# A change to a kernel

A Trainium2 kernel in raw Bass. Each change is traced through the code before it is run; then its result is given, and at the end why.

## The inputs

From the reference program:

~~~python
D_MODEL = 1024
BATCH = 1
SEQ = 512
DEPTH = 2
N_A = DEPTH // 2
N_B = DEPTH - N_A
N_VRES = max(N_A - 1, 0)
HEAD_DIM = 64
N_HEADS = D_MODEL // HEAD_DIM
D_FF = 4 * D_MODEL
DECAY_LORA = 64
AAA_LORA = 64
MV_LORA = 32
GATE_LORA = 160
Q_BLOCK = 128
N_MOD = 6
NORM_EPS = 1e-6
GN_EPS = 64e-5
L2_EPS = 1e-12
CTX_LEN = 256
GRID_W = 64
N_MIXERS = 2
EXPAND = 2
D_INNER = EXPAND * D_MODEL
MLSTM_HEADS = 4
MLSTM_HEAD_DIM = D_INNER // MLSTM_HEADS
CHUNK = 64
CONV_K = 3
FOURIER_GROUPS = 8
FOURIER_GROUP_DIM = D_INNER // FOURIER_GROUPS
N_MLSTM_LAYERS = (DEPTH + 1) // 2
N_FOURIER_LAYERS = DEPTH // 2
LAST_MLSTM = ((DEPTH - 1) // N_MIXERS) * N_MIXERS
EPS = 1e-6
H = MLSTM_HEADS
DH = MLSTM_HEAD_DIM
_drawn_inputs = setup_inputs
def setup_inputs(seed=0):
    out = dict(first_inputs(seed))
    for name, value in second_inputs(seed + 1).items():
        if name != "x":
            out[name + "_2"] = value
    return out
def setup_inputs(seed=0):
    import zlib
    import numpy as np
    out = dict(_drawn_inputs(seed))
    spreads = {}
    factors = {'rw_w1': 8.0,
     'rw_w2': 8.0,
     'rw_kk': 3.925,
     'rw_ka': 3.745,
     'rw_lnw': 4.175,
     'rw_lnb': 6.234,
     'kv_norm_g': 8.0,
     'kv_mod_b': 8.0,
     'kv_kg': 8.0,
     'fx_qg': 8.0,
     'm_conv_b_2': 2.97,
     'm_b_i_2': 8.0}
    for name, (base, spread) in spreads.items():
        noise = np.random.default_rng([zlib.crc32(name.encode()), seed]).standard_normal(out[name].shape)
        drawn = base * np.exp(spread * noise) if base else spread * noise
        out[name] = __import__('jax').numpy.asarray(drawn.astype(out[name].dtype))
    for name, factor in factors.items():
        out[name] = (out[name] * factor).astype(out[name].dtype)
    return out
~~~

## The kernel

This version passes the check below. Parts that the changes do not touch are left out, as marked.

~~~python
from contextlib import ExitStack
import numpy as np
import concourse.bass as bass
from concourse import mybir
F32 = mybir.dt.float32
F32R = mybir.dt.float32r
ACT = mybir.ActivationFunctionType
ALU = mybir.AluOpType
AX = mybir.AxisListType
ds = bass.ds
P = 128
T = 512
D = 1024
KT = D // P
TX = 256
TA = TX + T
NF = 4 * D // P
E2 = 2048
ET = E2 // P
# ... lines 20 to 25 stand in the diff
LAGGED = (*(f"{n}{j}" for n in ("kk_squared", "kk_summed", "scale_used", "centred", "bonus_used", "y_summed")
            for j in range(2)), "scale_spread",
          *(f"acc_free{b}" for b in range(NACC)), "mat_by_act", "mat_by_dve", "mid_ready", "qk_sum", "qk_sum",
          "o_gated", "gt_used0", "gt_used1", "gt_used2", "gt_used3")
HALF = 0.6065306597126334
NORM_EPS, GN_EPS = 1e-6, 64e-5
def cols(v):
    return np.ascontiguousarray(np.asarray(v).reshape(-1, P).T)
def blocks(w, width=256, kt=8):
    w = np.asarray(w)
    rows, n = w.shape
    b = w.reshape(rows // (P * kt), kt, P, n // width, width).transpose(3, 0, 2, 1, 4)
    b = b.reshape(-1, P, kt * width)
    out = np.zeros((b.shape[0], P, BLK), w.dtype)
    out[:, :, :kt * width] = b
    return out
# ... lines 42 to 45 left out
def stream(x):
    def mlp(i):
        up, down = x["mlp_up"][i], x["mlp_down"][i]
# ... lines 49 to 84 left out
    for h in range(4):
        c, after = slice(512 * h, 512 * (h + 1)), slice(512 * (h + 1), 512 * (h + 2))
# ... lines 87 to 93 left out
        g[:, :, :12 * P] = gate.reshape(1, P, -1)
        if h < 3:
            seq.append(("split", f"xm{h + 1}", blocks(w_in[:, after])))
        seq += [("split", f"q{h}", blocks(x["m_w_q_2"][0, h], 512, 4)),
                ("split", f"k{h}", blocks(x["m_w_k_2"][0, h], 512, 4)),
                ("raw", f"gate{h}", g)]
    f_in = x["f_w_in_2"][0]
    seq += [("split", "o", blocks(w_in[:, E2:2 * E2])),
# ... lines 102 to 109 stand in the diff
    for i in range(2):
        v[f"nmix{i}"] = cols(x["norm_mix_g"][i])
        v[f"nmlp{i}"] = cols(x["norm_mlp_g"][i])
        v[f"modb{i}"] = cols(x["mod_b"][i])
        v[f"adab{i}"] = cols(x["b_ada_2"][i])
        v[f"n2{i}"] = cols(x["norm_g_2"][i])
    v["c"] = cols(x["c"])
    v["c3"] = np.stack([cols(x["c"]), cols(x["c_2"]), cols(x["c_ctx_2"])], 1).reshape(P, -1)
# ... lines 118 to 136 left out
def constants():
# ... lines 138 to 143 left out
    up, upi = same * (i[:, None] < i[None]), same * (i[:, None] <= i[None])
    c["mrec"] = np.concatenate([up, upi], 1)
    c["m16"] = i[:, None] // 16 == i[None] // 16
    c["mlow16"] = c["m16"] * (i[:, None] > i[None])
    c["keep"] = np.tile(np.arange(T) % CH != 0, (P, 1))
    c["causal"] = np.where(i[None] <= i[:, None], 0.0, -1e30)
    c["fwd"] = (i[:, None] <= i[None]) * 1.0
    c["rev"] = (i[:, None] >= i[None]) * 1.0
    c["epsn"] = np.full((P, 1), NORM_EPS)
# ... lines 153 to 164 stand in the diff
    vec, con = vectors(x), constants()
    ch, tok = dft_tables()
    arrays = {
        "wst": np.concatenate([b for _, _, b in seq]),
        "vec": np.concatenate(list(vec.values()), 1),
        "con": np.concatenate(list(con.values()), 1),
        "xT": np.ascontiguousarray(np.asarray(x["x"])[0].T.reshape(KT, P, T).transpose(1, 0, 2)),
        "cT": np.ascontiguousarray(np.asarray(x["ctx_2"])[0].T.reshape(KT, P, TX).transpose(1, 0, 2)),
# ... lines 173 to 176 left out
    for table, parts in ((vat, vec), (cat, con)):
        at = 0
# ... lines 179 to 188 left out
class Engine:
    def __init__(self, book, name):
        self.book, self.name, self.latest = book, name, None
        self.made, self.took = {}, {}
    def up(self, sem):
        self.made[sem] = self.made.get(sem, 0) + 1
        self.latest = sem
        return sem, 1
    def up16(self, sem):
        self.made[sem] = self.made.get(sem, 0) + 16
        self.latest = sem
        return sem, 16
    def used(self, sem):
        return sem, self.book.base.get(sem, 0) + self.took[sem]
    def skip(self, sem, k):
        self.took[sem] = self.took.get(sem, 0) + k
    def last(self):
        return self.latest, self.book.base.get(self.latest, 0) + self.made[self.latest]
    def need(self, sem, k=1):
        self.took[sem] = self.took.get(sem, 0) + k
        return sem, self.book.base.get(sem, 0) + self.took[sem]
    def again(self, sem):
        n = self.took.get(sem, 0)
# ... lines 212 to 214 left out
        return [(sem, self.book.base.get(sem, 0) + n)]
    def loop(self, e, n, body):
        made, took, latest = dict(self.made), dict(self.took), self.latest
        body(Dry(), 0)
        dm = {s: v - made.get(s, 0) for s, v in self.made.items()}
        dt = {s: v - took.get(s, 0) for s, v in self.took.items()}
        def at(start, step, i):
            return {s: start.get(s, 0) + (i * step[s] if step[s] else 0) for s in step}
        self.latest = latest
        with e.Fori(0, n) as i:
# ... lines 225 to 249 stand in the diff
        ring_at = (nc.sbuf_base + 31) // 32 * 32
        fixed("split_ring", [P, 2 * SPL * BLK])
        whi, wlo = (nc.alloc_sbuf_tensor_at(n, [P, SPL, BLK], F32R, offset=ring_at + 4 * j * SPL * BLK)
                    for j, n in enumerate(("whi", "wlo")))
        scaled = nc.alloc_sbuf_tensor_at("scaled", [P, KT, 256], F32, offset=ring_at)
        csum = nc.alloc_sbuf_tensor_at("csum", [P, COND_TURN, 2, 256], F32, offset=ring_at + 4 * BLK)
        vec = fixed("vec_sb", [P, A["vec"].shape[1]])
        con = fixed("con_sb", [P, A["con"].shape[1]])
# ... lines 258 to 270 left out
        def tiles(name, at, n=None, dt=F32, shape=None):
            shape = shape or [P, n, T]
            words = int(np.prod(shape[1:]))
            assert at * T + words <= NT * T, (name, at, words, NT)
            if name not in named:
                named[name] = nc.alloc_sbuf_tensor_at(name, shape, dt, offset=off0 + at * 2048)
            return named[name]
        ps = ctx.enter_context(nc.psum_tensor("ps", [P, 8, 512], F32))
        def V(name, i=None, n=1):
            at, width = vat[name]
            return vec[:, at:at + width] if i is None else vec[:, at + i:at + i + n]
        def C(name):
            at, width = cat[name]
# ... lines 284 to 286 left out
        seqno, firsts, n_split, n_raw = [], {}, 0, 0
# ... lines 288 to 301 left out
        def settle(e):
            e.nop(nofuse=True)
        def load_weights(sp, upto):
            upto = min(upto, len(raws))
            while sent["dma"] < upto:
                r = sent["dma"]
                if r < RAW:
                    sp.dma_start(wraw[:, r], A["wst"][r]).then_inc(w_full[r], 16)
# ... lines 310 to 330 left out
        def split_weights(pool, upto):
            upto = min(upto, n_split)
            while sent["pool"] < upto:
# ... lines 334 to 340 left out
                def one(k, i):
# ... lines 342 to 347 left out
                    pool.tensor_tensor(wlo[:, s], wraw[:, f], whi[:, s].bitcast(F32),
                                       ALU.subtract).then_inc(w_split, 1)
# ... lines 350 to 366 left out
        acc_ready = sem("acc_ready")
        acc_free = [sem(f"acc_free{b}") for b in range(NACC)]
        turn = {"acc": 0}
        def block_of(e, q, i, xhi, xlo, nk, width, tokens=((0, T),), k0=0, first=True, final=True, m0=0, mn=None,
# ... lines 371 to 376 left out
            for m in range(width // P if mn is None else mn):
                for a, (t0, nt) in enumerate(tokens):
# ... lines 379 to 397 left out
                    if final:
                        o.then_inc(*PE.up(acc_ready))
        def tokens_of(e, q, i, xhi, xlo, nk=8, width=256):
# ... lines 401 to 404 left out
            for t in range(T // P):
# ... lines 406 to 416 left out
                o.then_inc(*PE.up(acc_ready))
# ... lines 418 to 421 left out
        def bank():
            b = turn["evac"] % NACC
            turn["evac"] += 1
            return b
        sq, rms, nt = (tiles(n, 24 + 2 * j, 2) for j, n in enumerate(("sq", "rms", "nt")))
        hh, hl = tiles("hh", 8, KT, F32R), tiles("hl", 16, KT, F32R)
# ... lines 428 to 443 left out
        def norm_dve(e, src, gain, shift=None, n=T, hi=None, lo=None, plain=None):
# ... lines 445 to 455 left out
            def low(k):
                e.wait_ge(*VE.need(sem("rounded")))
                e.scalar_tensor_tensor(lo(k), nt[:, k % 2, :n], shift(k), hi(k).bitcast(F32), ALU.add,
                                       ALU.subtract).then_inc(*VE.up(sem("x_ready")))
            for k in range(KT):
                if k >= 2 and not plain:
                    e.wait_ge(*VE.last())
                to = plain(k) if plain and shift is None else nt[:, k % 2, :n]
# ... lines 464 to 495 left out
        x_sb = tiles("x", 0, KT)
        phase_start()
        with nc.Block() as block:
            @block.sync
            def _(sp):
                sp.dma_start(vec[:], A["vec"]).then_inc(*SP.up16(sem("vec_loaded")))
                sp.dma_start(con[:], A["con"]).then_inc(*SP.up16(sem("con_loaded")))
                sp.dma_start(x_sb[:], A["xT"]).then_inc(*SP.up16(sem("x_loaded")))
                load_weights(sp, ahead("mod0")[0])
                sp.wait_ge(sem("vec_loaded"), 16)
                sp.wait_ge(sem("con_loaded"), 16)
                sp.wait_ge(sem("x_loaded"), 16)
            @block.gpsimd
            def _(pool):
                for k, name in enumerate(LAGGED):
                    pool.memset(started[:, k:k + 1], 0.0).then_inc(*GP.up(sem(name)))
                split_weights(pool, ahead("mod0")[1])
            @block.scalar
            def _(act):
                act.wait_ge(*AC.need(sem("vec_loaded"), 16))
                act.activation(cact[:], V("c"), ACT.Silu).then_inc(*AC.up(sem("cond")))
                act.activation(cact3[:].rearrange("p c k -> p (c k)"), V("c3"),
                               ACT.Silu).then_inc(*AC.up(sem("cond")))
            @block.tensor
            def _(pe):
                pe.wait_ge(*PE.need(sem("cond"), 2))
                cond_blocks(pe, "mod0", cact[:].rearrange("p (k c) -> p k c", c=1), 1, ps[:, 7, :])
            @block.vector
            def _(dve):
                dve.wait_ge(w_cond, firsts["mod0"][1] + 8)
                dve.wait_ge(*VE.need(sem("vec_loaded"), 16))
                dve.tensor_tensor(mod[0][:, :16], ps[:, 7, :16], V("modb0", 0, 16), ALU.add).then_inc(*VE.up(sem("dve")))
# ... lines 528 to 531 left out
            def _(dve):
                dve.memset(hpad[:, :, 0:1], 0.0).then_inc(*VE.up(sem("dve")))
                gains(dve, 0, V("nmix0"), mod[0][:, 8:16])
                norm_dve(dve, lambda k: x_sb[:, k], lambda k: coef[:, 0, k:k + 1], lambda k: mod[0][:, k:k + 1],
                         plain=lambda k: hpad[:, k, 1:])
            @block.scalar
            def _(act):
                norm_act(act, lambda k: x_sb[:, k], 7)
            @block.tensor
            def _(pe):
                norm_pe(pe, 7)
# ... lines 543 to 551 left out
        with nc.Block() as block:
            names = ("wr", "w1", "a1", "wk", "wv", "w2a2", "g1")
            @block.sync
            def _(sp):
                load_weights(sp, ahead(*names)[0])
            @block.gpsimd
            def _(pool):
                split_weights(pool, ahead(*names)[1])
# ... lines 560 to 576 left out
            def _(dve):
                def mixing(j, buf, done):
                    if done:
                        dve.wait_ge(*VE.need(acc_ready, done))
                    for k in range(KT + 1):
                        if k < KT:
                            dve.tensor_tensor(dif[:, k % 2], hpad[:, k, :T], hpad[:, k, 1:],
                                              ALU.subtract).then_inc(*VE.up(sem("dve")))
# ... lines 585 to 587 left out
                        if k:
                            dve.wait_ge(*VE.need(sem("mix_high")))
                            dve.tensor_tensor(buf[1][:, k - 1], mix[:, (k - 1) % 2], buf[0][:, k - 1].bitcast(F32),
                                              ALU.subtract).then_inc(*VE.up(sem("mix_ready")))
                def hidden_low(x, lo, hi):
                    dve.wait_ge(*VE.need(sem("hid_high")))
                    dve.tensor_tensor(lo, x, hi.bitcast(F32), ALU.subtract).then_inc(*VE.up(sem("hid_ready")))
# ... lines 595 to 606 left out
            def _(act):
                def high(buf, tiles_=range(KT)):
                    for k in tiles_:
                        act.wait_ge(*AC.need(sem("mixed")))
                        act.activation(buf[0][:, k], mix[:, k % 2], ACT.Copy).then_inc(*AC.up(sem("mix_high")))
                def read_out(dst, func, bias=0.0, rows=slice(0, P)):
                    b = bank()
                    act.wait_ge(*AC.need(acc_ready))
                    act.activation(dst, ps[rows, b], func, bias=bias).then_inc(*AC.up(acc_free[b]))
                def hidden(x, func, hi, rows=slice(0, P)):
                    read_out(x, func, rows=rows)
                    act.wait_ge(*AC.last())
                    act.activation(hi, x, ACT.Copy).then_inc(*AC.up(sem("hid_high")))
# ... lines 620 to 642 left out
        def work(name, n=1, shape=None):
            at = [next(w) for _ in range(n)]
# ... lines 645 to 679 left out
        with nc.Block() as block:
            @block.sync
            def _(sp):
                load_weights(sp, ahead("ada0c")[0])
# ... lines 684 to 710 left out
            def _(pe):
                n_act, n_dve = WKV_ACT, WKV_DVE
                def turn_of(e, i):
                    ready, last, made = {}, {}, {"a": 0, "v": 0}
                    seen, wanted = {"a": 0, "v": 0}, []
                    def wait_for_wanted():
                        for to, s, tot in (("a", ev_a, n_act), ("v", ev_v, n_dve)):
                            latest = max([n for t, n in wanted if t == to] + [0])
                            if latest > seen[to]:
                                e.wait_ge(s, book.base.get(s, 0) + i * tot + latest)
# ... lines 721 to 988 left out
            def _(dve):
                chain = sem("dve")
                at = vat["pair"][0]
# ... lines 992 to 1144 left out
        def one_of(buf, i):
            return buf[:, ds(i, 1)].rearrange("p a t -> p (a t)")
# ... lines 1147 to 1160 left out
            def _(sp):
                load_weights(sp, ahead(*names)[0])
            @block.gpsimd
            def _(pool):
                split_weights(pool, ahead(*names)[1])
            @block.tensor
            def _(pe):
                block_of(pe, firsts["g2"][1], 0, sgh, sgl, 2, D)
                pe.wait_ge(*PE.need(sem("x_ready"), KT))
                linear(pe, "wo", hh, hl)
            @block.scalar
            def _(act):
                for k in range(KT):
                    act.wait_ge(*AC.need(acc_free[k % NACC]))
                    act.activation(hh[:, k], yg[:, k % 2], ACT.Copy).then_inc(*AC.up(sem("rounded")))
                act.dma_start(x_sb[:], A["xT"]).then_inc(*AC.up16(sem("x_again")))
# ... lines 1177 to 1212 left out
                def _(dve):
                    norm_dve(dve, lambda k: x_sb[:, k], lambda k: coef[:, gain_no, k:k + 1],
                             lambda k: shift[:, k:k + 1], hi=lambda k: hh[:, k], lo=lambda k: hl[:, k])
                @block.scalar
                def _(act):
                    norm_act(act, lambda k: x_sb[:, k], 7, lambda k: shift[:, k:k + 1], hi=lambda k: hh[:, k])
                @block.tensor
                def _(pe):
                    norm_pe(pe, 7)
# ... lines 1222 to 1224 left out
        def mlp_phase(layer):
            order = [("up", 0), ("up", 1), ("down", 0), ("up", 2), ("down", 1), ("up", 3), ("down", 2), ("down", 3)]
# ... lines 1227 to 1230 left out
                def _(sp):
                    load_weights(sp, ahead(*names)[0])
                @block.gpsimd
                def _(pool):
                    split_weights(pool, ahead(*names)[1])
                @block.tensor
                def _(pe):
                    for name, (what, q) in zip(names, order):
                        if what == "up":
                            linear(pe, name, hh, hl)
                        else:
                            pe.wait_ge(*PE.need(sem("mid_ready"), KT))
                            linear(pe, name, midh[q % 2], midl[q % 2])
# ... lines 1244 to 1293 left out
            def _(sp):
                load_weights(sp, ahead(*names)[0])
            @block.gpsimd
            def _(pool):
                split_weights(pool, ahead(*names)[1])
            @block.tensor
            def _(pe):
                linear(pe, "kvk", hh, hl)
                block_of(pe, firsts["kvf"][1], 0, hh, hl, KT, P)
                for j in range(4):
                    tokens_of(pe, firsts["kvv"][1] + j, 0, hh, hl)
# ... lines 1305 to 1343 left out
            def _(sp):
                load_weights(sp, ahead("fq")[0])
            @block.gpsimd
            def _(pool):
                split_weights(pool, ahead("fq")[1])
            @block.tensor
            def _(pe):
                linear(pe, "fq", hh, hl)
# ... lines 1352 to 1407 left out
            def _(dve):
                dve.wait_ge(*VE.need(sem("f_turned")))
                dve.tensor_copy(ftok[:], ps[:, 7, :64].rearrange("p (t h) -> p t h", h=16)).then_inc(*VE.up(sem("dve")))
                dve.wait_ge(*VE.need(sem("qk_rms")))
                dve.reciprocal(qk_rms[:], qk_rms[:]).then_inc(*VE.up(sem("qk_inverse")))
# ... lines 1413 to 1564 left out
            def _(sp):
                load_weights(sp, ahead("fo")[0])
            @block.gpsimd
            def _(pool):
                split_weights(pool, ahead("fo")[1])
            @block.tensor
            def _(pe):
                linear(pe, "fo", oh, ol)
            @block.vector
            def _(dve):
                add_to_x(dve, lambda m: mod[1][:, ds(16 + m, 1)])
# ... lines 1576 to 1581 left out
                def _(dve):
                    norm_dve(dve, lambda k: x[:, k], lambda k: g[:, k:k + 1],
                             plain=lambda k: out_tiles[:, k])
                @block.scalar
                def _(act):
                    norm_act(act, lambda k: x[:, k], 7)
                @block.tensor
                def _(pe):
                    norm_pe(pe, 7)
# ... lines 1591 to 1595 left out
        d_keep = nc.dram_tensor("d_keep", (P, KT, T), F32, kind="Internal").ap()
        for src, gain_no, shift, part, n in ((x_sb, 5, ada0[:, 0, 0:8], LAT, T), (ctx_sb, 6, ada0[:, 1, 0:8],
                                                                                   slice(0, TX), TX)):
            phase_start()
            with nc.Block() as block:
                @block.sync
                def _(sp):
                    if n == TX:
                        sp.dma_start(d_keep, x_sb[:]).then_inc(*SP.up16(sem("x_kept")))
                        sp.wait_ge(*SP.need(sem("x_kept"), 16))
                @block.vector
                def _(dve):
                    norm_dve(dve, lambda k: src[:, k], lambda k: coef[:, gain_no, k:k + 1],
                             lambda k: shift[:, k:k + 1], n=n, hi=lambda k: h2h[:, k, part],
                             lo=lambda k: h2l[:, k, part])
                @block.scalar
                def _(act):
                    norm_act(act, lambda k: src[:, k], 7, lambda k: shift[:, k:k + 1], n=n, hi=lambda k: h2h[:, k, part])
                    if n == T:
                        act.dma_start(ctx_sb[:], A["cT"]).then_inc(*AC.up16(sem("ctx_loaded")))
                        act.wait_ge(*AC.last())
                @block.tensor
                def _(pe):
                    norm_pe(pe, 7, n=n)
# ... lines 1620 to 1625 left out
        rowt = fixed("rowt", [P, NACC])
# ... lines 1627 to 1629 left out
        d_x = nc.dram_tensor("d_x", (4, P, 4, T), F32, kind="Internal").ap()
        d_h = nc.dram_tensor("d_h", (4, P, 4, T), F32, kind="Internal").ap()
        spans = ((0, TX), (TX, T))
        KS = 512 ** -0.5
        order = [("xm", 0, n) for n in range(8)]
# ... lines 1635 to 1639 left out
        with nc.Block() as block:
# ... lines 1641 to 1645 left out
            def _(sp):
                load_weights(sp, ahead(*names)[0])
            @block.gpsimd
            def _(pool):
                split_weights(pool, ahead(*names)[1])
            @block.tensor
            def _(pe):
                made = [0]
                def bank_free():
                    made[0] += 1
                    return [taken(*order[made[0] - 1 - NACC])] if made[0] > NACC else []
                def tile_bank():
                    b = turn["acc"] % NACC
                    turn["acc"] += 1
                    for w in bank_free():
                        pe.wait_ge(*w)
                    return b
# ... lines 1663 to 1666 left out
                for h in range(HM):
# ... lines 1668 to 1670 left out
                    for s in range(6):
# ... lines 1672 to 1674 left out
                        o.then_inc(*PE.up(acc_ready))
# ... lines 1676 to 1690 left out
                    for s in range(6):
# ... lines 1692 to 1695 left out
                        o.then_inc(*PE.up(acc_ready))
            @block.scalar
            def _(act):
                def read_out(dst, n, **kw):
                    b = bank()
                    act.wait_ge(*AC.need(acc_ready))
                    act.activation(dst, ps[:, b, :n], ACT.Copy, **kw).then_inc(*AC.up(acc_taken))
# ... lines 1703 to 1705 left out
                def silu(h, m):
# ... lines 1707 to 1710 left out
                    act.dma_start(d_x[h, :, m], xc[:, m % 2, LAT]).then_inc(*AC.up16(sem(f"skip_sent{m % 2}")))
                    act.activation(xch[:, m], xc[:, m % 2], ACT.Copy).then_inc(*AC.up(sem("xc_high")))
                for m in range(4):
                    xm_tile(0, m)
                for h in range(HM):
# ... lines 1716 to 1724 left out
                    act.dma_start(d_v[h], ssb[:]).then_inc(*AC.up16(sem("v_sent")))
# ... lines 1726 to 1733 left out
                    act.dma_start(d_s[h], ssb[:]).then_inc(*AC.up16(sem("s_sent")))
# ... lines 1735 to 1738 left out
            def _(dve):
# ... lines 1740 to 1762 left out
                def low(m):
                    dve.wait_ge(*VE.need(sem("xc_high")))
                    dve.tensor_tensor(xcl[:, m], xc[:, m % 2], xch[:, m].bitcast(F32),
                                      ALU.subtract).then_inc(*VE.up(sem("xc_ready")))
                    dve.wait_ge(*VE.last())
                for h in range(HM):
# ... lines 1769 to 1773 left out
                    dve.wait_ge(w_cond, firsts[f"gate{h}"][1] + 1)
# ... lines 1775 to 1789 left out
            def _(act):
                act.wait_ge(*AC.need(sem("gz_ready")))
                act.activation(gl[:], gz[:], ACT.Abs).then_inc(*AC.up(sem("gl")))
                act.wait_ge(*AC.last())
                act.activation(gl[:], gl[:], ACT.Exp, scale=-1.0).then_inc(*AC.up(sem("gl")))
                act.wait_ge(*AC.last())
                act.activation(gl[:], gl[:], ACT.Ln, bias=1.0).then_inc(*AC.up(sem("gl")))
# ... lines 1797 to 1825 left out
            def _(pe):
                pe.wait_ge(*PE.need(sem("gate_rows"), 4))
                for d in range(2):
                    for s in range(6):
                        o = pe.transpose(ps[:, 7, 24 * d + 4 * s:24 * d + 4 * s + 4], gnat[:, d, P * s:P * s + P],
                                         ident[:4, :4])
                o.then_inc(*PE.up(sem("g_turned")))
# ... lines 1833 to 1845 left out
        with nc.Block() as block:
            @block.sync
            def _(sp):
                for i in range(HM):
                    if i:
                        sp.wait_ge(*SP.need(sem("sw_ready"), len(parts)))
                    sp.dma_start(sld[:], d_s[i]).then_inc(*SP.up16(sem("s_in")))
                    for m in range(4):
                        if i:
                            sp.wait_ge(*SP.need(sem("h_done")))
                        sp.dma_start(vld[:, :, P * m:P * m + P],
                                     d_v[i, :, :, P * m:P * m + P]).then_inc(*SP.up16(sem(f"v_in{m}")))
# ... lines 1858 to 1912 left out
            def _(act):
                def spread_taken(n):
                    act.wait_ge(*AC.need(sem("spread")))
                    if n < 2:
                        act.activation(mb[:, n], ps[:, 6 + n], ACT.Copy).then_inc(*AC.up(sem("spread_taken")))
# ... lines 1918 to 1928 left out
                def result(i, m):
# ... lines 1930 to 1932 left out
                    act.activation(hb[i % 2][:, m], ps[:, m], ACT.Copy).then_inc(*AC.up(sem("h_taken")))
                def send(i):
                    act.wait_ge(*AC.need(sem("h_normed")))
                    act.dma_start(d_h[i], hb[i % 2][:]).then_inc(*AC.up16(sem("h_sent")))
# ... lines 1937 to 2034 left out
        y_sb = tiles("y_sb", 32, 16)
        skip_sb = tiles("skip_sb", 48, 16)
        yh, yl = tiles("yh", 48, 16, F32R), tiles("yl", 32, 16, F32R)
        gt_, yz = tiles("gt_", 64, 4), tiles("yz", 68, 4)
        def gated(e, func, free=None):
            for j in range(4):
                b = bank()
                for w in free(j) if free else ():
                    e.wait_ge(*w)
                e.wait_ge(*AC.need(acc_ready))
# ... lines 2045 to 2062 stand in the diff
            @block.tensor
            def _(pe):
                linear(pe, "o", h2h, h2l, tokens=((TX, T),))
            @block.scalar
            def _(act):
                AC.loop(act, 4, lambda e, i: gated(e, ACT.Sigmoid, lambda j: AC.again(sem(f"gt_used{j}"))))
# ... lines 2069 to 2076 stand in the diff
                        e.wait_ge(*VE.need(acc_free[j]))
                        e.tensor_tensor(y, y, gt_[:, j], ALU.mult).then_inc(*VE.up(sem(f"gt_used{j}")))
                        e.wait_ge(*VE.last())
                        e.scalar_tensor_tensor(y, one_of(skip_sb, 4 * i + j), vec[:, ds(vat["skip"][0] + 4 * i + j, 1)],
                                               y, ALU.mult, ALU.add).then_inc(*VE.up(sem("dve")))
                VE.loop(dve, 4, four)
        def silu_phase(name, xhi, xlo, **kw):
            phase_start()
            with nc.Block() as block:
                @block.sync
                def _(sp):
                    load_weights(sp, ahead(name)[0])
                @block.gpsimd
                def _(pool):
                    split_weights(pool, ahead(name)[1])
                @block.tensor
                def _(pe):
                    linear(pe, name, xhi, xlo, **kw)
                @block.scalar
                def _(act):
                    def four(e, i):
                        gated(e, ACT.Silu)
                        for j in range(4):
                            e.wait_ge(*AC.need(sem(f"gated{j}")))
                            settle(e)
                            e.activation(one_of(yh, 4 * i + j), yz[:, j], ACT.Copy).then_inc(*AC.up(sem("y_high")))
                    AC.loop(act, 4, four)
                @block.vector
                def _(dve):
                    def four(e, i):
# ... lines 2107 to 2110 left out
                        for j in range(4):
                            e.wait_ge(*VE.need(sem("y_high")))
                            e.tensor_tensor(one_of(yl, 4 * i + j), yz[:, j], one_of(yh, 4 * i + j).bitcast(F32),
                                            ALU.subtract).then_inc(*VE.up(sem("dve")))
                        e.wait_ge(*VE.last())
                    VE.loop(dve, 4, four)
        def wide_out(name, gate):
            phase_start()
            with nc.Block() as block:
                @block.sync
                def _(sp):
                    load_weights(sp, ahead(name)[0])
                @block.gpsimd
                def _(pool):
                    split_weights(pool, ahead(name)[1])
                @block.tensor
                def _(pe):
                    q = firsts[name][1]
                    def pair(e, i):
                        for j in range(2):
                            open_bank = {}
                            for k in range(2):
                                block_of(e, q + 2 * j + k, 4 * i, yh, yl, KT, 256, k0=KT * k, first=k == 0,
                                         final=k == 1, open_bank=open_bank)
                    PE.loop(pe, 2, pair)
                @block.vector
                def _(dve):
# ... lines 2138 to 2216 stand in the diff
        plain_norm(x_sb, V("normf"), res)
        phase_start()
# ... lines 2219 to 2226 stand in the diff
    x = {k: np.asarray(v) for k, v in inputs.items()}
    arrays, plan, vat, cat = layout(x)
    nc = bacc.Bacc("TRN2", target_bir_lowering=False, num_devices=1)
    A = {n: nc.dram_tensor(n, a.shape, F32, kind="ExternalInput").ap() for n, a in arrays.items()}
    out = nc.dram_tensor("out", (P, KT, T), F32, kind="ExternalOutput").ap()
    program(nc, A, out, plan, vat, cat)
    r = run_bass_kernel_spmd(nc, [arrays], core_ids=[0])
    got = np.asarray(r.results[0]["out"])
    return np.ascontiguousarray(got.transpose(2, 1, 0).reshape(1, T, D))
~~~

## The check

Each version is built for the chip and then run in the instruction-level simulator with its race detector on. The run must end, and the outputs must be finite and agree with the reference within bounds. A version can fail by a data race, a semaphore race, a deadlock, NaN or inf, wrong values, a read of memory that it has not written, or a refusal by the build. The simulator fills memory that was never written with NaN and refuses most reads of bytes that still belong to an earlier tile.

## Change 1, to the kernel above

~~~diff
--- before.py
+++ after.py
@@ -20,6 +20,7 @@
 CH = 64
 NC = T // CH
 BLK = 2048
+HC = 257
 RAW, SPL = 2, 2
 COND_TURN = 10
 NACC = 4
@@ -102,8 +103,8 @@
             ("split", "z", blocks(w_in[:, 2 * E2:])),
             ("split", "mo", blocks(x["m_w_out_2"][0])),
             ("split", "fu", blocks(f_in[:, :E2])),
-            ("split", "fz", blocks(f_in[:, E2:])),
-            ("split", "fo2", blocks(x["f_w_out_2"][0]))]
+            ("split", "fz", blocks(np.asarray(f_in)[:, E2 + folded_channels()])),
+            ("split", "fo2", blocks(np.asarray(x["f_w_out_2"][0])[folded_channels()]))]
     return seq
 def vectors(x):
     v = {}
@@ -153,12 +154,18 @@
     c["zero"] = np.zeros((P, 1))
     c["epsg"] = np.full((P, 1), GN_EPS)
     return {k: np.asarray(v, np.float32) for k, v in c.items()}
+def folded_channels():
+    order = [np.concatenate([np.arange(P), [P], np.arange(2 * P - 1, P, -1)]) + 2 * P * g for g in range(ET // 2)]
+    return np.concatenate(order)
 def dft_tables():
-    a = 2 * np.pi * (np.arange(256)[:, None] * np.arange(256)[None] % 256) / 256
-    ch = np.concatenate([np.cos(a), np.sin(a)], 1).reshape(2, P, 512).transpose(1, 0, 2)
-    b = 2 * np.pi * (np.arange(T)[:, None] * np.arange(T)[None] % T) / T
+    a = 2 * np.pi * (np.arange(256)[:, None] * np.arange(P + 1)[None] % 256) / 256
+    sin = np.sin(a[:, :P])
+    ch = np.concatenate([np.cos(a), sin], 1).reshape(2, P, HC).transpose(1, 0, 2)
+    b = 2 * np.pi * (np.arange(T)[:, None] * np.arange(HC)[None] % T) / T
     f = (T * 256) ** -0.5
-    tok = np.stack([np.cos(b) * f, -np.sin(b) * f]).reshape(2, 4, P, T).transpose(2, 0, 1, 3)
+    low = -np.sin(b) * f
+    low[:, [0, HC - 1]] = 0.0
+    tok = np.stack([np.cos(b) * f, low]).reshape(2, 4, P, HC).transpose(2, 0, 1, 3)
     return ch.reshape(P, -1).astype(np.float32), tok.reshape(P, -1).astype(np.float32)
 def layout(x):
     seq = stream(x)
@@ -225,25 +232,49 @@
             self.made, self.took = at(made, dm, i), at(took, dt, i)
             body(e, i)
         self.made, self.took = at(made, dm, n), at(took, dt, n)
+class Signal:
+    def __init__(self, by, handle):
+        self.by, self.handle, self.base, self.made = by, handle, 0, 0
+    def inc(self):
+        self.made += 1
+        return self.handle, 1
+    def dma(self):
+        self.made += 16
+        return self.handle, 16
+    def at(self, n):
+        return self.handle, self.base + n
 class Book:
     def __init__(self, nc, ctx):
         self.nc, self.ctx, self.base, self.sems = nc, ctx, {}, {}
+        self.spare, self.live = {}, []
         self.engines = [Engine(self, n) for n in ("pe", "act", "dve", "pool", "sp")]
     def sem(self, name):
         if name not in self.sems:
             self.sems[name] = self.ctx.enter_context(self.nc.semaphore(name))
         return self.sems[name]
+    def flag(self, by, name):
+        spare = self.spare.setdefault(by, [])
+        s = spare.pop() if spare else Signal(by, self.ctx.enter_context(self.nc.semaphore(name)))
+        self.live.append(s)
+        return s
+    def release(self):
+        for s in self.live:
+            s.base, s.made = s.base + s.made, 0
+            self.spare[s.by].append(s)
+        self.live = []
     def phase(self):
         for g in self.engines:
             for s, n in g.made.items():
                 self.base[s] = self.base.get(s, 0) + n
             g.made, g.took, g.latest = {}, {}, None
+        self.release()
 def program(nc, A, out, plan, vat, cat):
     ctx = ExitStack()
     with ctx:
         book = Book(nc, ctx)
         PE, AC, VE, GP, SP = book.engines
         sem = book.sem
+        signal = book.flag
         def fixed(name, shape, dt=F32):
             return ctx.enter_context(nc.sbuf_tensor(name, shape, dt))
         wraw = fixed("wraw", [P, RAW, BLK])
@@ -2045,18 +2076,18 @@
                 e.activation(gt_[:, j], ps[:, b], func).then_inc(*AC.up(acc_free[b]))
         phase_start()
         with nc.Block() as block:
-            names = ("o",)
+            x_back = signal("sp", "x_back")
+            y_in = [signal("sp", f"y_and_skip_in{h}") for h in range(4)]
             @block.sync
             def _(sp):
                 for h in range(4):
-                    sp.dma_start(y_sb[:, 4 * h:4 * h + 4], d_h[h]).then_inc(*SP.up16(sem(f"y_in{h}")))
-                    sp.dma_start(skip_sb[:, 4 * h:4 * h + 4], d_x[h]).then_inc(*SP.up16(sem(f"skip_in{h}")))
-                sp.dma_start(x_sb[:], d_keep).then_inc(*SP.up16(sem("x_back")))
+                    sp.dma_start(y_sb[:, 4 * h:4 * h + 4], d_h[h]).then_inc(*y_in[h].dma())
+                    sp.dma_start(skip_sb[:, 4 * h:4 * h + 4], d_x[h]).then_inc(*y_in[h].dma())
+                sp.dma_start(x_sb[:], d_keep).then_inc(*x_back.dma())
                 load_weights(sp, ahead("o")[0])
-                sp.wait_ge(*SP.need(sem("x_back"), 16))
+                sp.wait_ge(*x_back.at(16))
                 for h in range(4):
-                    sp.wait_ge(*SP.need(sem(f"y_in{h}"), 16))
-                    sp.wait_ge(*SP.need(sem(f"skip_in{h}"), 16))
+                    sp.wait_ge(*y_in[h].at(32))
             @block.gpsimd
             def _(pool):
                 split_weights(pool, ahead("o")[1])
@@ -2069,8 +2100,7 @@
             @block.vector
             def _(dve):
                 for h in range(4):
-                    dve.wait_ge(*VE.need(sem(f"y_in{h}"), 16))
-                    dve.wait_ge(*VE.need(sem(f"skip_in{h}"), 16))
+                    dve.wait_ge(*y_in[h].at(32))
                 def four(e, i):
                     for j in range(4):
                         y = one_of(y_sb, 4 * i + j)
@@ -2138,79 +2168,139 @@
                     add_to_x(dve, gate)
         silu_phase("z", h2h, h2l, tokens=((TX, T),))
         wide_out("mo", lambda m: ada0[:, 0, ds(16 + m, 1)])
-        dch, dtok = tiles("dch", 24, shape=[P, 2, 512]), tiles("dtok", 64, shape=[P, 2, 4, T])
-        u_sb, ucs = tiles("u_sb", 26, 4), tiles("ucs", 48, 8)
+        dch, dtok = tiles("dch", 24, shape=[P, 2, HC]), tiles("dtok", 66, shape=[P, 2, 4, HC])
+        u_sb, bsin, mid_row = tiles("u_sb", 26, 4), tiles("bsin", 30, shape=[P, 2, HC]), tiles("mid_row", 65, shape=[8, T])
+        ucs = tiles("ucs", 48, shape=[P, 8, 4, HC])
         sq, rms, nt = (tiles(n, 24 + 2 * j, 2) for j, n in enumerate(("sq", "rms", "nt")))
         norm_phase(7, ada1[:, 0:8])
+        NG = 8
         phase_start()
         with nc.Block() as block:
-            f_taken, per_turn = sem("f_taken"), 16
-            def ftaken(i, n):
-                return f_taken, book.base.get(f_taken, 0) + NACC + per_turn * i + n + 1
+            u_read, spec_done = signal("act", "u_read"), signal("pe", "spectrum_done")
+            spec_act, spec_dve = signal("act", "spectrum_read_by_act"), signal("dve", "spectrum_read_by_dve")
+            cos_done, sin_done, sin_read = signal("pe", "cos_done"), signal("pe", "sin_done"), signal("act", "sin_read")
+            y_done, y_mirrored = signal("dve", "y_half_done"), signal("act", "y_mirrored")
+            tables_in = signal("sp", "tables_in")
+            mid_row_ready, mid_placed = signal("act", "mid_row_ready"), signal("sp", "mid_row_placed")
             @block.sync
             def _(sp):
-                sp.dma_start(dch[:].rearrange("p a c -> p (a c)"), A["dch"]).then_inc(*SP.up16(sem("dch_in")))
-                sp.dma_start(dtok[:].rearrange("p a b c -> p (a b c)"), A["dtok"]).then_inc(*SP.up16(sem("dtok_in")))
+                sp.dma_start(dch[:].rearrange("p a c -> p (a c)"), A["dch"]).then_inc(*tables_in.dma())
+                sp.dma_start(dtok[:].rearrange("p a b c -> p (a b c)"), A["dtok"]).then_inc(*tables_in.dma())
                 load_weights(sp, ahead("fu")[0])
+                sp.wait_ge(*y_mirrored.at(2 * NG))
+                sp.wait_ge(*mid_row_ready.at(2))
+                sp.dma_start(y_sb[0:1, 1::2, :], mid_row[:]).then_inc(*mid_placed.dma())
+                sp.wait_ge(*mid_placed.at(16))
             @block.gpsimd
             def _(pool):
                 split_weights(pool, ahead("fu")[1])
             @block.tensor
             def _(pe):
-                pe.wait_ge(*PE.need(sem("dch_in"), 16))
-                pe.wait_ge(*PE.need(sem("dtok_in"), 16))
-                def two_groups(e, i):
-                    made, seen = [0], [-NACC - 1]
-                    def wait_taken(n):
-                        if n > seen[0]:
-                            e.wait_ge(*ftaken(i, n))
-                            seen[0] = n
-                    def bank_free():
-                        made[0] += 1
-                        seen[0] = made[0] - 1 - NACC
-                        return [ftaken(i, seen[0])]
-                    def tile_bank(operand):
-                        b = turn["acc"] % NACC
-                        turn["acc"] += 1
-                        made[0] += 1
-                        wait_taken(max(made[0] - 1 - NACC, operand))
-                        return b
-                    for h in range(2):
-                        block_of(e, firsts["fu"][1] + h, 2 * i, hh, hl, KT, 256, bank_free=bank_free)
-                    for h in range(2):
-                        for t in range(4):
-                            b = tile_bank(2 * h + 1)
-                            for k in range(2):
-                                o = e.matmul(ps[:, b], u_sb[:, 2 * h + k, P * t:P * t + P], dch[:, k], start=k == 0,
-                                             stop=k == 1)
-                            o.then_inc(*PE.up(acc_ready))
-                    for h in range(2):
-                        for m in range(2):
-                            b = tile_bank(4 + 4 * h)
-                            for t in range(4):
-                                wait_taken(4 + 4 * h + t)
-                                for c in range(2):
-                                    o = e.matmul(ps[:, b], ucs[:, 4 * h + t, 256 * c + P * m:256 * c + P * m + P],
-                                                 dtok[:, c, t], start=t == 0 and c == 0, stop=t == 3 and c == 1)
-                            o.then_inc(*PE.up(acc_ready))
-                PE.loop(pe, 4, two_groups)
+                made = [0]
+                def bank_free():
+                    made[0] += 1
+                    return [u_read.at(made[0] - NACC)] if made[0] > NACC else []
+                def project(g):
+                    block_of(pe, firsts["fu"][1] + g, 0, hh, hl, KT, 256, bank_free=bank_free)
+                def channels(g):
+                    pe.wait_ge(*u_read.at(2 * g + 2))
+                    for t in range(4):
+                        b = 4 + t % 2
+                        n = 2 * g + t // 2
+                        if n:
+                            pe.wait_ge(*(spec_dve if t % 2 else spec_act).at(n))
+                        for k in range(2):
+                            o = pe.matmul(ps[:, b, :HC], u_sb[:, 2 * (g % 2) + k, P * t:P * t + P], dch[:, k],
+                                          start=k == 0, stop=k == 1)
+                        o.then_inc(*spec_done.inc())
+                def positions(g):
+                    pe.wait_ge(*spec_act.at(2 * g + 2))
+                    pe.wait_ge(*spec_dve.at(2 * g + 2))
+                    if g:
+                        pe.wait_ge(*sin_read.at(g))
+                    for t in range(4):
+                        o = pe.matmul(ps[:, 7, :HC], ucs[:, g, t, P + 1:], dtok[:, 1, t], start=t == 0, stop=t == 3)
+                    o.then_inc(*sin_done.inc())
+                    if g:
+                        pe.wait_ge(*y_done.at(2 * g))
+                    for t in range(4):
+                        o = pe.matmul(ps[:, 6, :HC], ucs[:, g, t, :P], dtok[:, 0, t], start=t == 0, stop=t == 3)
+                    o.then_inc(*cos_done.inc())
+                def middle():
+                    pe.wait_ge(*spec_act.at(2 * NG))
+                    pe.wait_ge(*spec_dve.at(2 * NG))
+                    for t in range(4):
+                        o = pe.matmul(ps[:NG, 5, :HC], ucs[:, :, t, P], dtok[:, 0, t], start=t == 0, stop=t == 3)
+                    o.then_inc(*spec_done.inc())
+                project(0)
+                project(1)
+                pe.wait_ge(*tables_in.at(32))
+                channels(0)
+                for g in range(2, NG):
+                    project(g)
+                    positions(g - 2)
+                    channels(g - 1)
+                positions(NG - 2)
+                channels(NG - 1)
+                middle()
+                positions(NG - 1)
             @block.scalar
             def _(act):
-                for j in range(NACC):
-                    act.activation(rowt[:, j:j + 1], con[:, 0:1], ACT.Copy).then_inc(*AC.up(f_taken))
-                def two_groups(e, i):
-                    for n in range(per_turn):
-                        b = bank()
-                        e.wait_ge(*AC.need(acc_ready))
-                        if n < 4:
-                            to = u_sb[:, n]
-                        elif n < 12:
-                            to = ucs[:, n - 4]
-                        else:
-                            to = one_of(y_sb, 4 * i + n - 12)
-                            settle(e)
-                        e.activation(to, ps[:, b], ACT.Copy).then_inc(*AC.up(f_taken))
-                AC.loop(act, 4, two_groups)
+                def project(g):
+                    for k in range(2):
+                        act.wait_ge(*AC.need(acc_ready))
+                        if k == 0 and g >= 2:
+                            act.wait_ge(*spec_done.at(4 * (g - 1)))
+                        act.activation(u_sb[:, 2 * (g % 2) + k], ps[:, (2 * g + k) % NACC], ACT.Copy).then_inc(*u_read.inc())
+                def channels(g):
+                    for t in (0, 2):
+                        act.wait_ge(*spec_done.at(4 * g + t + 1))
+                        act.activation(ucs[:, g, t], ps[:, 4, :HC], ACT.Copy).then_inc(*spec_act.inc())
+                def positions(g):
+                    act.wait_ge(*sin_done.at(g + 1))
+                    if g >= 2:
+                        act.wait_ge(*y_done.at(2 * (g - 1)))
+                    act.activation(bsin[:, g % 2], ps[:, 7, :HC], ACT.Copy).then_inc(*sin_read.inc())
+                def mirrored(g):
+                    act.wait_ge(*y_done.at(2 * g + 2))
+                    for m in range(2):
+                        act.activation(y_sb[:, 2 * g + m, HC:], y_sb[:, 2 * g + 1 - m, HC - 2:0:-1],
+                                       ACT.Copy).then_inc(*y_mirrored.inc())
+                def middle():
+                    act.wait_ge(*spec_done.at(4 * NG + 1))
+                    act.activation(mid_row[:, :HC], ps[:NG, 5, :HC], ACT.Copy).then_inc(*mid_row_ready.inc())
+                    act.wait_ge(*mid_row_ready.at(1))
+                    act.activation(mid_row[:, HC:], mid_row[:, HC - 2:0:-1], ACT.Copy).then_inc(*mid_row_ready.inc())
+                project(0)
+                project(1)
+                channels(0)
+                for g in range(2, NG):
+                    project(g)
+                    positions(g - 2)
+                    channels(g - 1)
+                    mirrored(g - 2)
+                positions(NG - 2)
+                channels(NG - 1)
+                mirrored(NG - 2)
+                middle()
+                positions(NG - 1)
+                mirrored(NG - 1)
+            @block.vector
+            def _(dve):
+                def channels(g):
+                    for t in (1, 3):
+                        dve.wait_ge(*spec_done.at(4 * g + t + 1))
+                        dve.tensor_copy(ucs[:, g, t], ps[:, 5, :HC]).then_inc(*spec_dve.inc())
+                def positions(g):
+                    dve.wait_ge(*sin_read.at(g + 1))
+                    dve.wait_ge(*cos_done.at(g + 1))
+                    for m, op in enumerate((ALU.add, ALU.subtract)):
+                        dve.tensor_tensor(y_sb[:, 2 * g + m, :HC], ps[:, 6, :HC], bsin[:, g % 2], op).then_inc(*y_done.inc())
+                channels(0)
+                for g in range(1, NG):
+                    positions(g - 1)
+                    channels(g)
+                positions(NG - 1)
         silu_phase("fz", hh, hl)
         wide_out("fo2", lambda m: ada1[:, ds(16 + m, 1)])
         res = tiles("res", 32, KT)
@@ -2219,8 +2309,9 @@
         with nc.Block() as block:
             @block.sync
             def _(sp):
-                sp.dma_start(out, res[:]).then_inc(*SP.up16(sem("out_written")))
-                sp.wait_ge(*SP.need(sem("out_written"), 16))
+                out_written = signal("sp", "out_written")
+                sp.dma_start(out, res[:]).then_inc(*out_written.dma())
+                sp.wait_ge(*out_written.at(16))
 def kernel(**inputs):
     import concourse.bacc as bacc
     from concourse.bass_utils import run_bass_kernel_spmd
~~~

### Trace

1. The diff in order.
- `HC = 257` is added.
- `fz` columns and `fo2` rows are permuted by `folded_channels()`.
- `dft_tables` shrinks to 257 columns for both channels and positions.
- `Signal`, `Book.flag` and `Book.release` add semaphores owned by one engine and recycled at each phase.
- The `o` phase moves its loads to `x_back` and four `y_in`, with two DMAs on each.
- The tiles `dtok`, `bsin` and `mid_row` are placed anew, and `dch`, `dtok` and `ucs` get new shapes.
- The Fourier phase is unrolled over 8 groups, on banks 0-3, 4, 5, 6 and 7.
- The final store uses a `Signal`.

2. Permutation. For group g the order is 256g plus 0..127, then 128, then 255 down to 129: 128+1+127 = 256 entries. Tile 2g+1 therefore holds channel 128 in row 0 and channel 256-c in row c. `f_in[:, :E2]` stays natural while the gate columns and output rows are permuted alike, so the later product and contraction agree.

3. Table shapes. Cosines give 129 columns (0..128) and `a[:, :P]` gives 128 sines, 257 in all, so `reshape(2, P, HC)` fits. `b` is 512 by 257, and `reshape(2, 4, P, HC)` fits. The zeroed columns 0 and 256 of `low` are sin(0) and sin(pi n), truly zero.

4. Values. The real transform is cos·cos minus sin·sin. `dtok[:, 1]` carries -sin, so `ALU.add` gives channel c and `ALU.subtract` gives channel 256-c. `ucs[..., P + 1:]` is columns 129..256, 128 sines, matching `ucs[..., :P]`. For positions 257..511, y[c, 512-n] equals y[256-c, n]; `HC - 2:0:-1` reads 255..1, 255 elements, and `HC:` writes 255. Position 257 gets 255 from the other tile, as required.

5. Is row 0 right? For c=0 both tiles hold channel 0, so the mirror into tile 2g is right. Tile 2g+1's row 0 must become channel 128. Its sine is zero, so `ucs[:, :, t, P]` times the cosine table is the whole value, on partitions 0..7 for g=0..7. Cosine is even, so the self-mirror of `mid_row` is right. The SP DMA sends row g to `y_sb[0:1, 1::2, :]`, tile 2g+1, in the same order.

6. Space, in slots of 512 words. `dch` is 514 words, 24 to just past 25; `u_sb` is 26-29; `bsin` ends 2 words into 31. `y_sb` is 32-47. `ucs` is 8224 words, 48 to 64 plus 32 words; `mid_row` is 65; `dtok` is 2056 words, 66 to 70 plus 8 words. `yz` already reaches 71, so all fit without overlap. `hh` and `hl` occupy 8-23. The slots shared with `sq`, `gt_` and `yz` belong to other phases.

7. `o` loads. `y_in[h].dma()` twice brings the total to 32, and both readers wait for 32. The Trainium skill's DMA page warns that two DMAs on one semaphore make intermediate counts ambiguous; no wait uses 16 here, so the full 32 means both landed. `tables_in.at(32)` has the same form. `x_back` has one DMA.

8. Recycling. `release` sets `s.base + s.made` and hands the signal back to the same `by`. The signals printed are created after their `phase_start()` and before the next. With `x_back` at 16 and each `y_in` at 32, a reused one starts at that base and `at(n)` adds it. No printed loop body calls `inc`, so no count is doubled by `Dry`. Fifteen signals replace thirteen named semaphores here, a growth of two; the total is not printed.

9. Projection banks. PE tile number `made` waits for `u_read.at(made - NACC)`: tile 5 needs 1, tile 16 needs 12. ACT reads bank `(2g + k) % 4`. Does PE start at bank 0? The `gated` code increments `acc_free[b]` and VE waits on `acc_free[j]` with j from 0, which needs the rotation at 0. ACT's unused `bank()` does no harm. `acc_ready` rises by 16 and is taken 16 times.

10. `u_sb` reuse. ACT `project(2)` waits for `spec_done` 4, the end of `channels(0)`; `project(7)` waits for 24, the end of `channels(5)`. Only k=0 waits, and ACT's later write follows it in the queue. PE `channels(g)` waits for `u_read` 2g+2.

11. Banks 4 and 5. At g=0, t=2, n=1 PE waits for `spec_act` 1. At g=3, t=1, n=6 it waits for `spec_dve` 6. At g=7, t=3, n=15. ACT and DVE read after `4g + t + 1`. `middle` writes bank 5 after `spec_dve` 16 and raises `spec_done` to 33, exactly ACT's wait.

12. Banks 6 and 7. PE positions(g) writes bank 7 after `sin_read` g and bank 6 after `y_done` 2g. ACT copies 7 to `bsin[g % 2]`; from g=2 it waits for `y_done` 2(g-1), which ends DVE's use of that slot. DVE waits for `sin_read` and `cos_done` g+1. Its `tensor_tensor` has one PSUM input and one SBUF input, which the Trainium skill's PSUM page permits. GpSimd touches none of these.

13. Accumulation. Each group is four matmuls with `start` at t=0 in a bank that holds no other open group. `[:NG, 5, :HC]` is 8 partitions and 1028 bytes, inside one bank.

14. Deadlock, middle trip g=3. PE: project 3, positions 1, channels 2. ACT: project 3, positions 1, channels 2, mirrored 1. DVE: positions 1, channels 2. PE positions 1 needs `spec` 4 and `y_done` 2, both from earlier trips. DVE positions 1 needs ACT's sine copy, which precedes channels 2 on ACT. PE t=3 needs `spec_dve` 5, from DVE's t=1 copy of this trip, issued after positions 1. No cycle. At the end, PE's `middle` needs `spec_dve` 16 from DVE channels 7, and ACT's `middle` comes after mirrored(6), which needs `y_done` 14 from DVE positions 6. Then positions(7) and mirrored(7) follow with `y_done` 16. SP's last waits come after `load_weights`, so prefetch is not held up.

15. Mirroring and placing. Mirror writes begin at 257, DVE writes end at 256, and the reads follow `y_done`. The DMA waits for `y_mirrored` 16, reached only when every mirror copy completed, each after its DVE writes. `mid_row`'s second copy waits for `mid_row_ready` 1, a same-engine dependency properly waited, and the DMA waits for 2. SP waits for `mid_placed` before the block ends.

16. New operand forms. A reversed fp32 read has step -1 in a later dimension; the Trainium skill's SBUF page measures VectorE reads with backward steps but does not say so for ScalarE. The DMA pairs `[1, 8, 512]` with `[8, 512]`: equal elements, partitions only in dim 0 on each side. Whether the builder demands equal rank is not printed. The strided stationary `[P, 8]` steps 1028 elements, within 16 bits.

17. Ranking: no ordering, value or space fault was found. The riskiest access is the DMA into row 0 of odd tiles; `sp.wait_ge(*y_mirrored.at(2 * NG))` orders it after the mirror's reads of those bytes. What remains is builder acceptance of that DMA's ranks and of the reversed slice. A pass is forecast.

Verdict before the run: it passes the check (chance of passing: 77 in 100).

### Result

The version passed the check.

## Why change 1 passed

A near version deadlocked:

~~~text
DeadlockException: Deadlock detected!
simulate(): machine quiescent with 26 timeline(s) still parked — deadlock:
  Core 0: ACT waits for DVE, DVE waits for PE, PE waits for ACT.
  The program has branches, so an instruction said to be still to come may never run.
  Core 0: ACT is stuck at I-18222 (Activation, kernel.py:2266): y_half_done (Sem24
~~~

From that version to this one:

~~~diff
--- before.py
+++ after.py
@@ -2262,4 +2262,5 @@
                         act.wait_ge(*y_done.at(2 * (g - 1)))
                     act.activation(bsin[:, g % 2], ps[:, 7, :HC], ACT.Copy).then_inc(*sin_read.inc())
+                def mirrored(g):
                     act.wait_ge(*y_done.at(2 * g + 2))
                     for m in range(2):
@@ -2278,8 +2279,11 @@
                     positions(g - 2)
                     channels(g - 1)
+                    mirrored(g - 2)
                 positions(NG - 2)
                 channels(NG - 1)
+                mirrored(NG - 2)
                 middle()
                 positions(NG - 1)
+                mirrored(NG - 1)
             @block.vector
             def _(dve):
@@ -2295,8 +2299,6 @@
                 channels(0)
                 for g in range(1, NG):
-                    if g >= 2:
-                        positions(g - 2)
+                    positions(g - 1)
                     channels(g)
-                positions(NG - 2)
                 positions(NG - 1)
         silu_phase("fz", hh, hl)
~~~

The riskiest point is the order around `y_done` on ACT and DVE. The first hunk had no `def mirrored(g)`, so ACT's `positions(0)` itself ended with `act.wait_ge(*y_done.at(2 * g + 2))`, value 2, before ACT's `channels(1)`. DVE ran `channels(0)`, `channels(1)` and only then `positions(0)`, which raises `y_done`.

In `channels(1)`, DVE's t=3 copy waits for `spec_done` 8. PE cannot issue its t=2 matmul there until `spec_act` reaches 3 (n = 2*1+1), and that count comes from ACT's `channels(1)`. So ACT waits for DVE, DVE for PE, PE for ACT, as the message says. It names ACT on `y_half_done`; that the group is 0 follows from the code.

Here DVE calls `positions(g - 1)` before `channels(g)`. `positions(0)` needs only `sin_read` 1 and `cos_done` 1, both made ahead of `channels(1)`. ACT calls `mirrored(g - 2)` after `channels(g - 1)`, so its wait no longer holds back `spec_act`. Traced by hand, either move alone breaks this cycle (not run). The rule is from the code: a queue's blocking wait must not precede work that its signaller needs first.

The trace in hindsight. The forecast was right. Step 14 decided it: it lists `mirrored 1` after `channels 2` on ACT and `positions 1` before `channels 2` on DVE, with `spec_dve` 5 for PE's t=3. It did not run PE's t=2 wait, `spec_act` 5, the place where the near version's corresponding wait closed the cycle. Step 13 is false as worded: only the groups in `positions` and `middle` are four matmuls with `start` at t=0, while each group in `channels` is two, with `start=k == 0`; its conclusion stands for `channels` too, since each such group closes before the bank's next one starts. Step 9 rests on the left-out body of `phase_start` for where the bank rotation starts. The pass settles step 16 for build and simulator: the reversed ScalarE read and the `[1, 8, 512]` from `[8, 512]` DMA were accepted. It shows nothing of either on a chip.

To carry over. When phase work is software-pipelined over several in-order engine queues, write each queue's call order side by side and follow every blocking wait to its increment, checking that no work queued behind that wait is needed first by the signaller.
